# A change to a kernel

A Trainium2 kernel in raw Bass. Each change is traced through the code before it is run; then its result is given, and at the end why.

## The inputs

From the reference program:

~~~python
D_MODEL = 2048
BATCH = 1
SEQ = 256
DEPTH = 2
CHUNK = 64
HEAD_DIM = 64
ROPE_THETA = 10000.0
EPS = 1e-6
NEG_INF = -1e30
A_HEADS = 8
A_BACK = 8
REL_CLIP = 128
A_WIDTH = A_HEADS * HEAD_DIM
B_HEADS = 16
B_KV_HEADS = 2
B_GROUP = B_HEADS // B_KV_HEADS
WINDOW = 128
B_BACK = WINDOW // CHUNK - 1
B_WIDTH = B_HEADS * HEAD_DIM
B_KV_WIDTH = B_KV_HEADS * HEAD_DIM
C_HEADS = 4
C_DIM = HEAD_DIM
C_VDIM = 2 * HEAD_DIM
C_WIDTH = C_HEADS * C_VDIM
Q_BLOCK = 128
MIX_WIDTH = A_WIDTH + B_WIDTH + C_WIDTH
IN_COLS = [A_WIDTH, A_WIDTH, A_WIDTH, B_WIDTH, B_KV_WIDTH, B_KV_WIDTH, C_WIDTH, C_WIDTH, C_WIDTH]
IN_WIDTH = sum(IN_COLS)
D_FF = 4 * D_MODEL
kernel_name = "hybrid_chunk_streaming_encoder"
_drawn_inputs = setup_inputs
def setup_inputs(seed: int = 0) -> dict:
    key = jax.random.key(seed)
    ks = jax.random.split(key, 20)
    f32 = jnp.float32
    def nrm(k, shape, scale):
        return jax.random.normal(k, shape, f32) * scale
    def gain(k, shape):
        return 1.0 + 0.02 * jax.random.normal(k, shape, f32)
    L = DEPTH
    return {
        "x": jax.random.normal(ks[0], (BATCH, SEQ, D_MODEL), f32),
        "norm1_g": gain(ks[1], (L, D_MODEL)),
        "w_in": nrm(ks[2], (L, D_MODEL, IN_WIDTH), D_MODEL ** -0.5),
        "a_qnorm_g": gain(ks[3], (L, HEAD_DIM)),
        "a_knorm_g": gain(ks[4], (L, HEAD_DIM)),
        "a_rel_bias": nrm(ks[5], (L, A_HEADS, 2 * REL_CLIP + 1), 0.1),
        "b_qnorm_g": gain(ks[6], (L, HEAD_DIM)),
        "b_knorm_g": gain(ks[7], (L, HEAD_DIM)),
        "b_sinks": nrm(ks[8], (L, B_HEADS), 0.5),
        "c_qnorm_g": gain(ks[9], (L, C_DIM)),
        "c_knorm_g": gain(ks[10], (L, C_DIM)),
        "c_lambda_q1": nrm(ks[11], (L, C_DIM), 0.1),
        "c_lambda_k1": nrm(ks[12], (L, C_DIM), 0.1),
        "c_lambda_q2": nrm(ks[13], (L, C_DIM), 0.1),
        "c_lambda_k2": nrm(ks[14], (L, C_DIM), 0.1),
        "c_subln_g": gain(ks[15], (L, C_VDIM)),
        "w_out": nrm(ks[16], (L, MIX_WIDTH, D_MODEL), MIX_WIDTH ** -0.5),
        "norm2_g": gain(ks[17], (L, D_MODEL)),
        "w_up": nrm(ks[18], (L, D_MODEL, D_FF), D_MODEL ** -0.5),
        "w_down": nrm(ks[19], (L, D_FF, D_MODEL), D_FF ** -0.5),
    }
def setup_inputs(seed=0):
    import zlib
    import numpy as np
    out = dict(_drawn_inputs(seed))
    spreads = {}
    factors = {'norm1_g': 3.223,
     'a_qnorm_g': 8.0,
     'a_knorm_g': 8.0,
     'a_rel_bias': 6.883,
     'b_qnorm_g': 8.0,
     'b_knorm_g': 8.0,
     'b_sinks': 8.0,
     'c_qnorm_g': 5.85,
     'c_knorm_g': 5.398,
     'c_lambda_q1': 4.092,
     'c_lambda_q2': 3.028,
     'c_lambda_k2': 2.67,
     'c_subln_g': 6.217}
    for name, (base, spread) in spreads.items():
        noise = np.random.default_rng([zlib.crc32(name.encode()), seed]).standard_normal(out[name].shape)
        drawn = base * np.exp(spread * noise) if base else spread * noise
        out[name] = __import__('jax').numpy.asarray(drawn.astype(out[name].dtype))
    for name, factor in factors.items():
        out[name] = (out[name] * factor).astype(out[name].dtype)
    return out
~~~

## The kernel

This version passes the check below. Parts that the changes do not touch are left out, as marked.

~~~python
from contextlib import ExitStack
import concourse.bass as bass
import numpy as np
from concourse import mybir
F32 = mybir.dt.float32
F32R = mybir.dt.float32r
I32 = mybir.dt.int32
ALU = mybir.AluOpType
ACT = mybir.ActivationFunctionType
AX_X = mybir.AxisListType.X
P = 128
D = 2048
SEQ = 256
DEPTH = 2
CHUNK = 64
HD = 64
EPS = 1e-6
MASKED = -8e30
RT = SEQ // P
KT = D // P
IN_W = 4352
D_FF = 4 * D
CW = 512
# ... lines 24 to 26 left out
PROJ = [("Cq", 2816, 512), ("Ck", 3328, 512), ("Cv", 3840, 512), ("Bkv", 2560, 256), ("Bq0", 1536, 512),
        ("Bq1", 2048, 512), ("Aq", 0, 512), ("Ak", 512, 512), ("Av", 1024, 512)]
NPROJ = len(PROJ)
UPC = 8
QK = [0, 1, 3, 4, 5, 6, 7]
# ... lines 32 to 38 stand in the diff
LOOP0 = UP0 + 32
LOOPS, LOOP_UNITS = 3, 64
DOWN3 = LOOP0 + LOOPS * LOOP_UNITS
UNITS = DOWN3 + 32
AHEAD = 4
RAWS = 8
# ... lines 45 to 66 stand in the diff
T_STEPS = sorted(T_USE)
T_NUMBER = {s: n for n, s in enumerate(T_STEPS)}
T_USES = len(T_STEPS)
T_BEFORE = 7
PANEL_STEPS = [s for s in T_STEPS if T_USE[s][0] != "qk"]
PANEL_NUMBER = {s: n for n, s in enumerate(PANEL_STEPS)}
PANELS = len(PANEL_STEPS)
PANELS_BEFORE = 6
# ... lines 75 to 83 stand in the diff
R_G1, R_G2, R_AQ, R_AK, R_SUB, ROWS = 0, 32, 64, 66, 68, 70
C_ID, C_MASK, C_MASKB, C_COS, C_SIN, CONSTS = 0, 128, 384, 640, 704, 768
# ... lines 86 to 91 stand in the diff
            c_knorm_g, c_lambda_q1, c_lambda_k1, c_lambda_q2, c_lambda_k2, c_subln_g, w_out, norm2_g, w_up, w_down,
            consts, out):
    with ExitStack() as ctx:
        def sb(name, shape, dt=F32):
            return ctx.enter_context(nc.sbuf_tensor(name, shape, dt))
        def sem(name):
            return ctx.enter_context(nc.semaphore(name))
        x = sb("x", [P, RT, D])
        xt = [sb(f"xt_{h}", [P, KT, SEQ], F32R) for h in ("hi", "lo")]
        ht = [sb(f"ht_{h}", [P, KT, SEQ], F32R) for h in ("hi", "lo")]
        raw_ring = sb("raw_ring", [P, RAWS, 2, CW])
        w_hi = sb("w_hi", [P, AHEAD, 2, CW], F32R)
        w_lo = sb("w_lo", [P, AHEAD, 2, CW], F32R)
        head_in = sb("head_in", [P, RT * CW])
        head_sq = sb("head_sq", [P, RT * CW])
# ... lines 107 to 113 left out
        rows = probs_t[0:ROWS, 0, 0:P]
        junk = probs_t[:, :, :].rearrange("p s n -> p (s n)")[:, 0:CW]
        mixed = sb("mixed", [P, 3, CW])
        panel = sb("panel", [P, 2, 2, SEQ])
        bias_t = sb("bias_t", [P, 8, SEQ])
        const = sb("const", [P, CONSTS])
# ... lines 120 to 122 left out
        par = sb("par", [P, DEPTH, PARS])
        cur = sb("cur", [P, PARS])
        x_sums = sb("x_sums", [P, 2, RT, 4])
        lam = sb("lam", [P, 2 * DEPTH])
# ... lines 127 to 133 stand in the diff
        ps_p = ctx.enter_context(nc.psum_tensor("ps_p", [P, CW], F32))
        ps_v = ctx.enter_context(nc.psum_tensor("ps_v", [P, CW], F32))
# ... lines 136 to 148 stand in the diff
        t_ready = sem("t_ready")
        t_free = sem("t_free")
        scored = sem("scored")
        maxed = sem("maxed")
        exped = sem("exped")
        combined = sem("combined")
        pt_ready = sem("pt_ready")
        pt_copied = sem("pt_copied")
        pv_ready = sem("pv_ready")
        pv_copied = sem("pv_copied")
        mix_ready = sem("mix_ready")
        panel_hi = sem("panel_hi")
        panel_done = sem("panel_done")
        x_squared = sem("x_squared")
        rstd_ready = sem("rstd_ready")
        relu2 = sem("relu2")
        h_hi = sem("h_hi")
# ... lines 166 to 175 stand in the diff
        sp_passed, dve_passed = sem("sp_passed"), sem("dve_passed")
        H_CHUNKS = 16
        class Place:
            def __init__(self, l, i=None):
                self.l, self.i = l, i
            def at(self, per_layer, n, per_turn=0):
                v = self.l * per_layer + n
                return v if self.i is None else v + self.i * per_turn
            def unit(self, u):
                return self.at(UNITS, u, LOOP_UNITS)
            def evictions(self, chunk):
                p = chunk % 2
                return self.at(EVICTIONS[p], before(chunk, p) + 1, LOOP_EVICTIONS)
# ... lines 189 to 231 left out
        def _(sp):
            for c in range(4):
                sp.dma_start(x[:, :, c * CW:(c + 1) * CW],
# ... lines 235 to 241 stand in the diff
            def mix(pl, s):
                chunk, k, cols = proj_or_out(s)
                if s < PU:
                    load(pl, s, w_in, IN_W, pl.l * (D * IN_W) + (k * 2 * P * IN_W + PROJ[chunk][1]), cols)
# ... lines 246 to 251 stand in the diff
                    sp.dma_start(bias_t[0:CHUNK, :, CHUNK:SEQ],
                                 bass.AP(ext_dram.tensor, at, [[1, CHUNK], [EXT, 8], [1, SEQ - CHUNK]])).then_inc(bias_loaded, 16)
                    sp.dma_start(bias_t[CHUNK:P, :, :],
                                 bass.AP(ext_dram.tensor, at, [[1, CHUNK], [EXT, 8], [1, SEQ]])).then_inc(bias_loaded, 16)
            def mlp(pl, s, part, buf, c, k, n):
                i = 0 if pl.i is None else pl.i
                if part == "up":
                    col = (c + (0 if s < LOOP0 else 4)) * CW + i * (4 * CW)
                    load(pl, s, w_up, D_FF, pl.l * (D * D_FF) + k * 2 * P * D_FF + col, CW)
# ... lines 261 to 267 stand in the diff
                load(Place(DEPTH), u, w_in, IN_W, u * 2 * P * IN_W, CW)
            for c in range(4):
                n = CHUNKS - 4 + c
                sp.wait_ge(evicted[n % 2], Place(DEPTH - 1).evictions(n) + 1)
                sp.dma_start(out[0, :, c * CW:(c + 1) * CW].rearrange("(r p) n -> p r n", p=P),
                             x[:, :, c * CW:(c + 1) * CW]).then_inc(stored, 16)
            sp.wait_ge(stored, 16 * 4)
        @block.tensor
        def _(pe):
            def three_passes(out_ap, t_hi, t_lo, m_hi, m_lo, start, stop):
# ... lines 278 to 288 stand in the diff
                                          src[1][:, kt, r * P:(r + 1) * P], w_hi[:, slot, j, 0:cols],
                                          w_lo[:, slot, j, 0:cols], first and j == 0, last and j == 1)
                mm.then_inc(unit_done, 1)
            def up_unit(pl, u, k, chunk):
# ... lines 293 to 299 stand in the diff
                        hi, lo = (w[:, slot, j, f * P:(f + 1) * P] for w in (w_hi, w_lo))
                        kt = 2 * k + j
                        last = k == UPC - 1 and j == 1
                        pe.matmul(o, hi, xt[0][:, kt, :], start=kt == 0 and f % 2 == 0, stop=False, skip_group_check=True)
# ... lines 304 to 312 stand in the diff
            def use_t(pl, s):
                use = T_USE[s]
                if use[0] == "qk":
                    c = use[1]
                    pe.wait_ge(normed, pl.at(len(QK), QK.index(c) + 1))
                    if c == 3:
                        blocks = [head_sq[:, r * SEQ + g * P:r * SEQ + (g + 1) * P] for g in range(2) for r in range(RT)]
                    else:
                        blocks = [head_in[:, use[2] * CW + b * P:use[2] * CW + (b + 1) * P] for b in range(4)]
# ... lines 322 to 401 left out
            def mlp(pl, s, part, buf, c, k, n):
                if part == "up":
                    if s < LOOP0 and c == 0:
                        pe.wait_ge(panel_done, pl.at(PANELS, PANELS_BEFORE + FIRST_X2 + k + 1))
                    up_unit(pl, s, k, n)
                else:
                    if k == 0 and c % 4 == 0:
                        done = (4 if s >= DOWN3 else 0) + 2 * (buf + 1) + (8 if s >= DOWN3 else 0)
                        pe.wait_ge(h_done, pl.at(H_CHUNKS, done, 4))
                    rows_unit(pl, s, ht, (8 * buf + 2 * k, 8 * buf + 2 * k + 1), n, k == 0, k == 3, CW)
# ... lines 412 to 424 stand in the diff
        def _(act):
            def split_hi(pl, u, cols=CW):
                act.wait_ge(raw_loaded[u % RAWS], pl.at(16 * UNITS // RAWS, 16 * (u // RAWS + 1), 16 * LOOP_UNITS // RAWS))
                act.wait_ge(unit_done, pl.unit(u + 1))
                act.copy(w_hi[:, u % AHEAD, :, 0:cols], raw_ring[:, u % RAWS, :, 0:cols]).then_inc(hi_ready, 1)
            def hi_of_panel(pl, s, n=None):
                if n is None:
                    n, use, wait = pl.at(PANELS, PANELS_BEFORE + PANEL_NUMBER[s]), T_USE[s], None
                    slot = PANEL_NUMBER[s] % 2
                    act.wait_ge(t_free, pl.at(T_USES, T_BEFORE + T_NUMBER[s] + 1))
                    k = use[1]
                    dst = xt[0] if use[0] in ("x1", "x2") else ht[0]
                else:
                    slot, k, dst = n % 2, n, xt[0]
                    act.wait_ge(t_free, n + 2)
                act.copy(dst[:, 2 * k:2 * k + 2, :], panel[:, slot, :, :]).then_inc(panel_hi, 1)
            def square_x(pl, which, c, count, waits):
                for s, v in waits:
                    act.wait_ge(s, v)
                for r in range(RT):
                    if count is not None or r:
                        act.wait_ge(x_squared, r if count is None else count + r)
                    act.activation(junk, x[:, r, c * CW:(c + 1) * CW], ACT.Square,
                                   accum_out=x_sums[:, which, r, c:c + 1]).then_inc(x_squared, 1)
            def evict_proj(pl, c):
                name, _, cols = PROJ[c]
# ... lines 451 to 465 stand in the diff
                act.wait_ge(t_ready, pl.at(T_USES, T_BEFORE + T_NUMBER[s] + 1))
                if c == 3:
                    act.copy(kb_t[:, :, :], ps_t[:, :]).then_inc(t_free, 1)
                    return
                dst = qk_t[{0: 0, 1: 1, 4: 2, 5: 1, 6: 0, 7: 1}[c]][:, :, r * P:(r + 1) * P]
                src = ps_t[:, :].rearrange("p (b q) -> p b q", b=4)
                if c == 7:
                    act.activation(dst, src, ACT.Copy, scale=cur[:, A_GAIN:A_GAIN + 1]).then_inc(t_free, 1)
                else:
                    act.copy(dst, src).then_inc(t_free, 1)
            def exponentials(pl, j):
                act.wait_ge(maxed, pl.at(JOBS, j + 2))
                s = probs[:, j % 3, :]
                act.activation(s[:, 0:P], s[:, 0:P], ACT.Exp, bias=neg_max[:, j, 0:1], scale=-1.0,
                               accum_out=sums[:, j, 0:1])
                last = act.activation(s[:, P:3 * P], s[:, P:3 * P], ACT.Exp, bias=neg_max[:, j, 1:2], scale=-1.0,
                                      accum_out=sums[:, j, 1:2])
                if 8 <= j < 24:
                    h = j - 8
                    last = act.activation(sink_e[:, h, :], neg_max[:, j, :], ACT.Exp, bias=cur[:, SINK + h:SINK + h + 1])
                last.then_inc(exped, 1)
            def copy_values(pl, f):
# ... lines 488 to 491 left out
                else:
                    q = (f - 4) // 4
                    dst = mixed[:, QUARTER_SLOT[q], :].rearrange("p (r h d) -> p r h d", r=RT, h=4)[:, :, f % 4, :]
                    src = ps_v[:, 0:P].rearrange("p (r d) -> p r d", r=RT)
                act.copy(dst, src).then_inc(pv_copied, 1)
            def mix(pl, s):
# ... lines 498 to 501 left out
                if s in EXPS_X2:
                    c = EXPS_X2[s]
# ... lines 504 to 511 stand in the diff
                    copy_qk(pl, s)
                if s - 1 in PANEL_NUMBER:
                    hi_of_panel(pl, s - 1)
            def activations(pl, s, part, c, k, n):
                if part == "up" and k == UPC - 1:
                    act.wait_ge(unit_done, pl.unit(s + 1 + AHEAD))
                    act.activation(mlp_t[c % 2][:, :], acc[:, 2 * (n % 2):2 * (n % 2) + 2, :].rearrange("p b n -> p (b n)"),
                                   ACT.Relu).then_inc(evicted[n % 2], 1)
# ... lines 520 to 524 left out
            def mlp(pl, s, part, buf, c, k, n):
# ... lines 526 to 530 left out
                if s in EXPS_X1_LATE:
                    cc = EXPS_X1_LATE[s]
                    m = CHUNKS - 4 + cc
# ... lines 534 to 540 stand in the diff
                for half in range(2):
                    act.dma_start(rows[row:row + DEPTH, half * HD:(half + 1) * HD], g).then_inc(rows_loaded, 16)
            act.dma_start(rows[R_SUB:R_SUB + DEPTH, :], c_subln_g).then_inc(rows_loaded, 16)
            act.dma_start(head_sq[0:DEPTH * 8, 0:RB], a_rel_bias.rearrange("l h n -> (l h) n")).then_inc(rel_loaded, 16)
            for n, g in enumerate((c_lambda_q1, c_lambda_k1, c_lambda_q2, c_lambda_k2)):
                act.dma_start(head_in[:, n * P:(n + 1) * P], bass.AP(g.tensor, 0, [[0, P], [1, P]])).then_inc(misc_loaded, 16)
            for n, g in enumerate((c_qnorm_g, c_knorm_g, b_knorm_g, b_qnorm_g)):
                act.dma_start(gains[:, :, n, :], bass.AP(g.tensor, 0, [[0, P], [HD, DEPTH], [1, HD]])).then_inc(misc_loaded, 16)
# ... lines 549 to 565 stand in the diff
        def _(dve):
            links = [0]
            def link(ins):
                links[0] += 1
                ins.then_inc(dve_chain, 1)
                dve.wait_ge(dve_chain, links[0])
            def split_lo(pl, u, cols=CW):
                dve.wait_ge(hi_ready, pl.unit(u + 1))
                dve.tensor_tensor(w_lo[:, u % AHEAD, :, 0:cols], raw_ring[:, u % RAWS, :, 0:cols],
                                  w_hi[:, u % AHEAD, :, 0:cols].bitcast(F32), ALU.subtract).then_inc(split_done, 1)
            def rsqrt(dst, sq, n, scale):
                v, a, y = (small[:, i, 0:n] for i in range(3))
                link(dve.tensor_scalar(v, sq, scale, EPS, ALU.mult, ALU.add))
                link(dve.tensor_scalar(a.bitcast(I32), v.bitcast(I32), 1, None, ALU.logical_shift_right))
                link(dve.tensor_scalar(y.bitcast(I32), a.bitcast(I32), -1.0, float(0x5F3759DF), ALU.mult, ALU.add))
                for turn in range(3):
                    link(dve.tensor_tensor(a, y, y, ALU.mult))
                    link(dve.scalar_tensor_tensor(a, a, -0.5, v, ALU.mult, ALU.mult))
# ... lines 584 to 590 stand in the diff
                    kind, k, g = use[0], use[1], cur
                    col = {"x1": G1 if s < PU else G1_NEXT, "x2": G2}.get(kind)
                    if col is not None:
                        gain = g[:, col + 2 * k:col + 2 * k + 2]
                    else:
                        col = SUBLN if kind == "mixC" else ONE
                        gain = bcast(g[:, col:col + 1], [P, 2])
                    dve.wait_ge(panel_done, pl.at(PANELS, PANELS_BEFORE + PANEL_NUMBER[s] - 1))
# ... lines 599 to 608 stand in the diff
                    use, slot = T_USE[s], PANEL_NUMBER[s] % 2
                    dve.wait_ge(panel_hi, pl.at(PANELS, PANELS_BEFORE + PANEL_NUMBER[s] + 1))
                    hi, lo = xt if use[0] in ("x1", "x2") else ht
                    k = use[1]
                else:
                    slot, k, (hi, lo) = n % 2, n, xt
                    dve.wait_ge(panel_hi, n + 1)
                dve.tensor_tensor(lo[:, 2 * k:2 * k + 2, :], panel[:, slot, :, :], hi[:, 2 * k:2 * k + 2, :].bitcast(F32),
                                  ALU.subtract).then_inc(panel_done, 1)
            def row_norm(pl, which):
# ... lines 619 to 621 left out
                if which == 0:
                    rsqrt(small[:, 4, 0:RT], tot, RT, 1.0 / D)
                    dve.tensor_copy(rstd[:, 0, :], small[:, 4, 0:RT]).then_inc(rstd_ready, 1)
                else:
                    rsqrt(small[:, 4, 0:RT], tot, RT, 1.0 / D)
# ... lines 627 to 633 stand in the diff
                rsqrt(small[:, 4, 0:n], small[:, 5, 0:n], n, 1.0 / HD)
            def head_norm(pl, c):
                if c in ROPED:
                    dve.wait_ge(roped, pl.at(len(ROPED), ROPED.index(c) + 1))
                if c == 3:
                    for r in range(RT):
                        src = head_in[:, r * P:(r + 1) * P].rearrange("p (g d) -> p g d", g=2).unsqueeze(2).to_broadcast([P, 2, 2, HD])
                        f = small[:, 4, 2 * r:2 * r + 2].unsqueeze(2).unsqueeze(3).to_broadcast([P, 2, 2, HD])
                        dst = head_sq[:, r * SEQ:(r + 1) * SEQ].rearrange("p (g t d) -> p g t d", g=2, t=2)
                        last = dve.tensor_tensor(dst, src, f, ALU.mult)
# ... lines 644 to 647 left out
            def mask_and_max(pl, j):
# ... lines 649 to 652 left out
                for r, (lo, n) in enumerate(((0, P), (P, SEQ))):
                    if j < 24:
                        col = C_MASK if j < 8 or r == 0 else C_MASKB
                        add = const[:, col + SEQ - n:col + SEQ]
                    else:
                        add = bass.AP(bias_t[:, :, :].tensor, (j - 24) * SEQ + n - 1, [[8 * SEQ, P], [-1, n]])
                    first = BIG if not 8 <= j < 24 else cur[:, NSINK + j - 8:NSINK + j - 7]
                    last = dve.tensor_tensor_reduce(probs[:, j % 3, lo:lo + n], ps_s[:, lo:lo + n], add, -0.125, first,
                                                    ALU.add, ALU.min, neg_max[:, j, r:r + 1])
                last.then_inc(maxed, 1)
# ... lines 663 to 677 stand in the diff
                dve.tensor_copy(probs_t[:, f % 2, :], ps_p[:, 0:3 * P]).then_inc(pt_copied, 1)
            def post_c(pl):
                dve.wait_ge(pv_copied, pl.at(FILLS, 5))
                for r in range(RT):
# ... lines 682 to 690 stand in the diff
                f = 4 + 4 * q
                dve.wait_ge(pv_copied, pl.at(FILLS, f + 5))
# ... lines 693 to 696 left out
                link(dve.reciprocal(small[:, 3, 0:8].rearrange("p (r h) -> p h r", r=RT), den))
                v = mixed[:, QUARTER_SLOT[q], :].rearrange("p (g d) -> p g d", d=HD)
# ... lines 699 to 705 stand in the diff
                if s == 2:
                    row_norm(pl, 0)
# ... lines 708 to 732 left out
            def mlp(pl, s, part, buf, c, k, n):
# ... lines 734 to 753 left out
                if late is not None:
# ... lines 755 to 757 left out
                    dve.tensor_tensor(ht[1][:, v, :].rearrange("p k n -> p (k n)"), mlp_t[q % 2][:, :],
                                      ht[0][:, v, :].bitcast(F32).rearrange("p k n -> p (k n)"), ALU.subtract).then_inc(h_done, 1)
# ... lines 760 to 763 left out
            dve.sem_inc(split_done, RAWS)
            dve.sem_inc(maxed, 1)
# ... lines 766 to 808 stand in the diff
                layer_steps(dve, l, mix, mlp)
                dve.sem_clear(dve_chain)
        @block.gpsimd
        def _(pool):
            links = [0]
            def link(ins):
                links[0] += 1
                ins.then_inc(pool_chain, 1)
                pool.wait_ge(pool_chain, links[0])
            def rope_tables(l):
                half = HD // 2
                cos, sin = (const[:, k:k + RT * half].rearrange("p (r d) -> p r d", r=RT) for k in (C_COS, C_SIN))
                for t in range(4):
                    for lo in (0, half):
# ... lines 823 to 825 left out
                        last = pool.tensor_tensor(rope_s[:, t, :, lo:lo + half], sin, other, ALU.mult)
                link(last)
            def chunk(l, c):
# ... lines 829 to 839 stand in the diff
                b = head_sq[:, 0:n].rearrange("p (r h d) -> p r h d", r=RT, h=heads)
                def table(rope, lo, m):
                    return rope[:, t, :, lo:lo + m].unsqueeze(2).to_broadcast([P, RT, heads, m])
                pool.wait_ge(summed, pl.at(len(QK), QK.index(c) + 1))
                pool.tensor_tensor(b[:, :, :, 0:half], a[:, :, :, half:HD], table(rope_s, 0, half), ALU.mult)
                link(pool.tensor_tensor(b[:, :, :, half:HD], a[:, :, :, 0:half], table(rope_s, half, half), ALU.mult))
# ... lines 846 to 857 stand in the diff
        "w_down"]
def _constants():
# ... lines 860 to 885 left out
~~~

## The check

Each version is built for the chip and then run in the instruction-level simulator with its race detector on. The run must end, and the outputs must be finite and agree with the reference within bounds. A version can fail by a data race, a semaphore race, a deadlock, NaN or inf, wrong values, a read of memory that it has not written, or a refusal by the build. The simulator fills memory that was never written with NaN and refuses most reads of bytes that still belong to an earlier tile.

## Change 1, to the kernel above

~~~diff
--- before.py
+++ after.py
@@ -32,7 +32,7 @@
 ROPED = [0, 1, 3, 4, 5]
 PU = NPROJ * UPC
 PAIRS_CB, PAIRS_A = [6, 7, 2, 3, 4, 5], [0, 1]
-OUT = ([(c, k) for c in (0, 1) for k in PAIRS_CB] + [(c, k) for c in (0, 1) for k in PAIRS_A]
+OUT = ([(c, k) for c in (0, 1) for k in PAIRS_CB] + [(c, k) for k in PAIRS_A for c in (0, 1)]
        + [(c, k) for c in (2, 3) for k in PAIRS_CB + PAIRS_A])
 OUT_LAST = {c: PU + max(i for i, u in enumerate(OUT) if u[0] == c) for c in range(4)}
 UP0 = PU + len(OUT)
@@ -45,22 +45,25 @@
 CHUNKS = NPROJ + 4 + 48
 EVICTIONS = [(CHUNKS + 1) // 2, CHUNKS // 2]
 LOOP_EVICTIONS = 6
+POOL_UNITS = list(range(58, 92, 3))
+VECTOR_SPLITS = UNITS - len(POOL_UNITS)
 JOBS = 32
-SCORES = {**{24 + j: j for j in range(8)}, **{48 + j: 8 + j for j in range(16)}, **{70 + j: 24 + j for j in range(8)}}
-COMBINE = {26 + 2 * h: h for h in range(4)}
+SCORES = {**{24 + 2 * j: j for j in range(8)}, **{48 + j: 8 + j for j in range(16)}, **{70 + j: 24 + j for j in range(8)}}
+EXPS = {s + 1: j for s, j in SCORES.items()}
+COMBINE = {28 + 4 * h: h for h in range(4)}
 FILLS = 28
-PROBS_T = {**{27 + 2 * h: h for h in range(4)}, **{50 + j: 4 + j for j in range(16)}, **{72 + j: 20 + j for j in range(8)}}
-VALUES = {s + 1: f for s, f in PROBS_T.items()}
-POST_C = 35
-QUARTERS = {**{55 + 4 * q: q for q in range(4)}, 77: 4, 81: 5}
+PROBS_T = {**{29 + 4 * h: h for h in range(4)}, **{50 + j: 4 + j for j in range(16)}, **{72 + j: 20 + j for j in range(8)}}
+VALUES = {s + 2: f for s, f in PROBS_T.items()}
+POST_C = 44
+QUARTERS = {**{56 + 4 * q: q for q in range(4)}, 78: 4, 82: 5}
 QUARTER_SLOT = [2, 0, 1, 2, 0, 1]
 T_USE = {1: ("x1", 6), 2: ("x1", 7), 13: ("qk", 0, 0), 14: ("qk", 0, 1), 21: ("qk", 1, 0), 22: ("qk", 1, 1),
-         37: ("qk", 3, 0), 38: ("mixC", 6), 39: ("mixC", 7), 45: ("qk", 4, 0), 46: ("qk", 4, 1), 53: ("qk", 5, 0),
-         54: ("qk", 5, 1), 57: ("mix", 2), 59: ("qk", 6, 0), 60: ("qk", 6, 1), 61: ("mix", 3), 65: ("mix", 4),
-         67: ("qk", 7, 0), 68: ("qk", 7, 1), 69: ("mix", 5), 79: ("mix", 0), 83: ("mix", 1)}
+         37: ("qk", 3, 0), 45: ("qk", 4, 0), 46: ("qk", 4, 1), 47: ("mixC", 6), 48: ("mixC", 7), 53: ("qk", 5, 0),
+         54: ("qk", 5, 1), 58: ("mix", 2), 59: ("qk", 6, 0), 60: ("qk", 6, 1), 62: ("mix", 3), 66: ("mix", 4),
+         67: ("qk", 7, 0), 68: ("qk", 7, 1), 70: ("mix", 5), 80: ("mix", 0), 84: ("mix", 1)}
 for _c in range(4):
     for _n in range(2):
-        T_USE[OUT_LAST[_c] + 2 + _n] = ("x2", 2 * _c + _n)
+        T_USE[OUT_LAST[_c] + 2 + _n + (1 if _c == 1 else 0)] = ("x2", 2 * _c + _n)
 for _c in range(3):
     for _n in range(2):
         T_USE[DOWN3 + 16 + 4 * _c + 3 + 2 + _n] = ("x1", 2 * _c + _n)
@@ -75,9 +78,9 @@
 PANEL_OF_MIX = {T_USE[s][1]: n for n, s in enumerate(PANEL_STEPS) if T_USE[s][0] in ("mix", "mixC")}
 FIRST_X2 = min(n for n, s in enumerate(PANEL_STEPS) if T_USE[s][0] == "x2")
 MIX_SOURCES = {6: 0, 7: 0, 2: 1, 3: 2, 4: 3, 5: 4, 0: 5, 1: 6}
-NORM_STEP = {c: 8 * c + 7 + d for c, d in ((0, 5), (1, 5), (3, 5), (4, 5), (5, 5), (6, 3), (7, 3))}
+NORM_STEP = {c: 8 * c + 7 + d for c, d in ((0, 5), (1, 5), (3, 5), (4, 5), (5, 5), (6, 2), (7, 2))}
 NORM_AT = {s: c for c, s in NORM_STEP.items()}
-STATS_AT = {8 * c + 7 + 2: c for c in QK}
+STATS_AT = {8 * c + 7 + 1: c for c in QK}
 EXPS_X1, EXPS_X2 = 0, {OUT_LAST[c] + 1: c for c in range(4)}
 EXPS_X1_LATE = {DOWN3 + 16 + 4 * c + 4: c for c in range(3)}
 G1, G1_NEXT, G2, A_GAIN, SUBLN, NLAM, SINK, NSINK, ONE, PARS = 0, 16, 32, 48, 49, 50, 51, 67, 83, 84
@@ -86,6 +89,8 @@
 BIG = 3.0e38
 def lam_init(layer):
     return 0.8 - 0.6 * float(np.exp(-0.3 * layer))
+def vector_splits(n):
+    return n - sum(u < n for u in POOL_UNITS)
 def before(n, parity):
     return (n + 1) // 2 if parity == 0 else n // 2
 def encoder(nc, x_in, norm1_g, w_in, a_qnorm_g, a_knorm_g, a_rel_bias, b_qnorm_g, b_knorm_g, b_sinks, c_qnorm_g,
@@ -127,7 +132,7 @@
         neg_max = sb("neg_max", [P, JOBS, RT])
         sums = sb("sums", [P, JOBS, RT])
         sink_e = sb("sink_e", [P, 16, RT])
-        small = sb("small", [P, 6, 16])
+        small = sb("small", [P, 7, 16])
         rstd = sb("rstd", [P, 2, RT])
         acc = ctx.enter_context(nc.psum_tensor("acc", [P, 4, CW], F32))
         ps_s = ctx.enter_context(nc.psum_tensor("ps_s", [P, CW], F32))
@@ -136,13 +141,14 @@
         ps_t = ctx.enter_context(nc.psum_tensor("ps_t", [P, CW], F32))
         ext_dram = nc.dram_tensor("ext_bias", (DEPTH, 8, EXT), F32, kind="Internal").ap()
         ident = const[:, C_ID:C_ID + P]
+        start_banks = [acc[:, 2, :], acc[:, 3, :], ps_s[:, :], ps_p[:, :], ps_v[:, :], ps_t[:, :]]
         raw_loaded = [sem(f"raw_loaded{i}") for i in range(RAWS)]
         hi_ready = sem("hi_ready")
         split_done = sem("split_done")
+        pool_split = sem("pool_split")
         unit_done = sem("unit_done")
         evicted = [sem("evicted0"), sem("evicted1")]
         proj_out = sem("proj_out")
-        squared = sem("squared")
         summed = sem("summed")
         roped = sem("roped")
         normed = sem("normed")
@@ -166,10 +172,9 @@
         h_done = sem("h_done")
         bias_loaded = sem("bias_loaded")
         x_loaded = [sem(f"x_loaded{c}") for c in range(4)]
-        rows_loaded, misc_loaded, rel_loaded = sem("rows_loaded"), sem("misc_loaded"), sem("rel_loaded")
+        const_loaded, rows_loaded, misc_loaded, rel_loaded = (sem(f"{n}_loaded") for n in ("const", "rows", "misc", "rel"))
         lam_dot, lam_exp = sem("lam_dot"), sem("lam_exp")
         ext_ready, ext_stored = sem("ext_ready"), sem("ext_stored")
-        par_ready = sem("par_ready")
         cur_ready = sem("cur_ready")
         dve_chain, pool_chain = sem("dve_chain"), sem("pool_chain")
         stored = sem("stored")
@@ -235,7 +240,10 @@
                              x_in[0, :, c * CW:(c + 1) * CW].rearrange("(r p) n -> p r n", p=P)).then_inc(x_loaded[c], 16)
             def load(pl, u, w, width, offset, cols):
                 at = sp.snap(offset)
-                sp.wait_ge(split_done, pl.unit(u + 1))
+                if u - RAWS in POOL_UNITS:
+                    sp.wait_ge(pool_split, pl.at(len(POOL_UNITS), POOL_UNITS.index(u - RAWS) + 1))
+                else:
+                    sp.wait_ge(split_done, pl.at(VECTOR_SPLITS, vector_splits(u - RAWS + 1) + RAWS, LOOP_UNITS))
                 sp.sem_inc(sp_passed, 1)
                 sp.dma_start(raw_ring[:, u % RAWS, :, 0:cols],
                              bass.AP(w.tensor, at, [[width, P], [P * width, 2], [1, cols]])).then_inc(raw_loaded[u % RAWS], 16)
@@ -246,6 +254,7 @@
                 else:
                     load(pl, s, w_out, D, pl.l * (D * D) + (k * 2 * P * D + (chunk - NPROJ) * CW), cols)
                 if s == 40:
+                    sp.wait_ge(ext_stored, 16)
                     at = sp.snap(pl.l * (8 * EXT) + 1 + CHUNK)
                     sp.wait_ge(maxed, pl.at(JOBS, 1))
                     sp.sem_inc(sp_passed, 1)
@@ -261,7 +270,6 @@
                 else:
                     row = (buf + (0 if s < DOWN3 else 2 * LOOPS)) * (D_FF // 8) + k * 2 * P
                     load(pl, s, w_down, D, pl.l * (D_FF * D) + i * (2 * (D_FF // 8) * D) + (row * D + (c % 4) * CW), CW)
-            sp.wait_ge(ext_stored, 16)
             with sp.Fori(0, DEPTH) as l:
                 layer_steps(sp, l, mix, mlp)
             for u in range(AHEAD):
@@ -278,11 +286,16 @@
                 pe.matmul(out_ap, t_hi, m_hi, start=start, stop=False, skip_group_check=True)
                 pe.matmul(out_ap, t_hi, m_lo, start=False, stop=False, skip_group_check=True)
                 return pe.matmul(out_ap, t_lo, m_hi, start=False, stop=stop, skip_group_check=True)
+            def unit_is_split(pl, u):
+                if u in POOL_UNITS:
+                    pe.wait_ge(pool_split, pl.at(len(POOL_UNITS), POOL_UNITS.index(u) + 1))
+                else:
+                    pe.wait_ge(split_done, pl.at(VECTOR_SPLITS, vector_splits(u + 1) + RAWS, LOOP_UNITS))
             def rows_unit(pl, u, src, kts, chunk, first, last, cols):
                 slot, p = u % AHEAD, chunk % 2
                 if first:
                     pe.wait_ge(evicted[p], pl.evictions(chunk))
-                pe.wait_ge(split_done, pl.unit(u + 1 + RAWS))
+                unit_is_split(pl, u)
                 for j, kt in enumerate(kts):
                     for r in range(RT):
                         mm = three_passes(acc[:, 2 * p + r, 0:cols], src[0][:, kt, r * P:(r + 1) * P],
@@ -293,7 +306,7 @@
                 slot, p = u % AHEAD, chunk % 2
                 if k == 0:
                     pe.wait_ge(evicted[p], pl.evictions(chunk))
-                pe.wait_ge(split_done, pl.unit(u + 1 + RAWS))
+                unit_is_split(pl, u)
                 for j in range(2):
                     for f in range(4):
                         o = acc[:, 2 * p + f // 2, (f % 2) * SEQ:(f % 2 + 1) * SEQ]
@@ -304,9 +317,9 @@
                         pe.matmul(o, hi, xt[1][:, kt, :], start=False, stop=False, skip_group_check=True)
                         mm = pe.matmul(o, lo, xt[0][:, kt, :], start=False, stop=last, skip_group_check=True)
                 mm.then_inc(unit_done, 1)
-            def transposes(blocks):
+            def transposes(blocks, bank=ps_t):
                 for n, b in enumerate(blocks):
-                    mm = pe.transpose(ps_t[:, n * P:(n + 1) * P], b, ident)
+                    mm = pe.transpose(bank[:, n * P:(n + 1) * P], b, ident)
                 mm.then_inc(t_ready, 1)
             def x_panel(k):
                 return [x[:, r, kt * P:(kt + 1) * P] for kt in (2 * k, 2 * k + 1) for r in range(RT)]
@@ -412,13 +425,12 @@
                 if s in T_USE:
                     use_t(pl, s)
             pe.sem_inc(unit_done, AHEAD)
-            pe.wait_ge(misc_loaded, 16 * 10)
+            pe.wait_ge(const_loaded, 16)
             pe.wait_ge(rows_loaded, 16 * 7)
-            pe.transpose(ps_t[:, 0:ROWS], rows, const[0:ROWS, C_ID:C_ID + ROWS]).then_inc(t_ready, 1)
+            pe.transpose(acc[:, 0, 0:ROWS], rows, const[0:ROWS, C_ID:C_ID + ROWS]).then_inc(t_ready, 1)
             for k in range(PANELS_BEFORE):
                 pe.wait_ge(x_loaded[k // 2], 16)
-                pe.wait_ge(t_free, k + 1)
-                transposes(x_panel(k))
+                transposes(x_panel(k), start_banks[k])
             with pe.Fori(0, DEPTH) as l:
                 layer_steps(pe, l, mix, mlp)
         @block.scalar
@@ -451,15 +463,19 @@
                 p = c % 2
                 act.wait_ge(unit_done, pl.unit(8 * c + 8 + AHEAD))
                 if c == 0:
+                    act.wait_ge(ext_stored, 16)
                     act.wait_ge(rstd_ready, pl.at(2, 1))
                 for r in range(RT):
                     scale = rstd[:, 0, r:r + 1]
                     if name == "Bkv":
+                        act.activation(head_sq[:, r * P:(r + 1) * P], acc[:, 2 * p + r, 0:P], ACT.Square, scale=scale)
                         act.activation(head_in[:, r * P:(r + 1) * P], acc[:, 2 * p + r, 0:P], ACT.Copy, scale=scale)
                         dst, src = v_b[:, r, :], acc[:, 2 * p + r, P:2 * P]
                     else:
                         dst = v_ca[:, r, :] if name in ("Cv", "Av") else head_in[:, r * CW:(r + 1) * CW]
                         src = acc[:, 2 * p + r, :]
+                        if name not in ("Cv", "Av"):
+                            act.activation(head_sq[:, r * CW:(r + 1) * CW], src, ACT.Square, scale=scale)
                     act.activation(dst, src, ACT.Copy, scale=scale).then_inc(proj_out if r == 0 else evicted[p], 1)
             def copy_qk(pl, s):
                 _, c, r = T_USE[s]
@@ -504,8 +520,8 @@
                     square_x(pl, 1, c, pl.at(16, 8 + 2 * c), [(evicted[(NPROJ + c) % 2], pl.evictions(NPROJ + c) + 1)])
                 if s < PU and s % UPC == UPC - 1:
                     evict_proj(pl, s // UPC)
-                if s in SCORES:
-                    exponentials(pl, SCORES[s])
+                if s in EXPS:
+                    exponentials(pl, EXPS[s])
                 if s in VALUES:
                     copy_values(pl, VALUES[s])
                 if s in T_USE and T_USE[s][0] == "qk":
@@ -534,7 +550,7 @@
                     square_x(pl, 0, cc, pl.at(16, 16 + 2 * cc), [(evicted[m % 2], pl.evictions(m) + 1)])
                 if s - 1 in PANEL_NUMBER:
                     hi_of_panel(pl, s - 1)
-            act.dma_start(const[:, :], consts).then_inc(misc_loaded, 16)
+            act.dma_start(const[:, :], consts).then_inc(const_loaded, 16)
             for g, row in ((norm1_g, R_G1), (norm2_g, R_G2)):
                 act.dma_start(rows[row:row + DEPTH * KT, :], g.rearrange("l (k p) -> (l k) p", p=P)).then_inc(rows_loaded, 16)
             for g, row in ((a_qnorm_g, R_AQ), (a_knorm_g, R_AK)):
@@ -549,17 +565,17 @@
             act.dma_start(par[:, :, SINK:SINK + 16],
                           bass.AP(b_sinks.tensor, 0, [[0, P], [16, DEPTH], [1, 16]])).then_inc(misc_loaded, 16)
             act.sem_inc(pv_copied, 1)
+            start = Place(0)
+            for n in range(PANELS_BEFORE):
+                if n < AHEAD:
+                    split_hi(start, n)
+                hi_of_panel(start, None, n)
+            for c in range(3):
+                square_x(start, 0, c, 2 * c if c else None, [(x_loaded[c], 16)])
             act.wait_ge(ext_ready, 1)
             act.dma_start(ext_dram.rearrange("l h n -> (l h) n"), head_sq[0:DEPTH * 8, 0:EXT]).then_inc(ext_stored, 16)
             act.wait_ge(lam_dot, 1)
             act.activation(lam[:, :], lam[:, :], ACT.Exp).then_inc(lam_exp, 1)
-            start = Place(0)
-            for n in range(PANELS_BEFORE):
-                hi_of_panel(start, None, n)
-                if n < AHEAD:
-                    split_hi(start, n)
-            for c in range(3):
-                square_x(start, 0, c, 2 * c if c else None, [(x_loaded[c], 16)])
             with act.Fori(0, DEPTH) as l:
                 layer_steps(act, l, mix, mlp)
         @block.vector
@@ -584,7 +600,7 @@
                     link(dve.scalar_tensor_tensor(y if turn < 2 else dst, a, 1.5, y, ALU.add, ALU.mult))
             def panel_v(pl, s, n=None):
                 if n is None:
-                    use, slot = T_USE[s], PANEL_NUMBER[s] % 2
+                    use, slot, bank = T_USE[s], PANEL_NUMBER[s] % 2, ps_t[:, :]
                     dve.wait_ge(t_ready, pl.at(T_USES, T_BEFORE + T_NUMBER[s] + 1))
                     if s == PANEL_STEPS[0]:
                         dve.wait_ge(cur_ready, pl.l + 1)
@@ -599,10 +615,11 @@
                 else:
                     slot = n % 2
                     dve.wait_ge(t_ready, n + 2)
+                    bank = start_banks[n]
                     gain = par[:, 0, G1 + 2 * n:G1 + 2 * n + 2]
                     if n >= 2:
                         dve.wait_ge(panel_done, n - 1)
-                dve.tensor_tensor(panel[:, slot, :, :], ps_t[:, :].rearrange("p (k q) -> p k q", k=2),
+                dve.tensor_tensor(panel[:, slot, :, :], bank.rearrange("p (k q) -> p k q", k=2),
                                   gain.unsqueeze(2).to_broadcast([P, 2, SEQ]), ALU.mult).then_inc(t_free, 1)
             def panel_lo(pl, s, n=None):
                 if n is None:
@@ -627,7 +644,7 @@
                     dve.tensor_tensor(rstd[:, 1, :], small[:, 4, 0:RT], small[:, 4, 0:RT], ALU.mult).then_inc(rstd_ready, 1)
             def head_sums(pl, c):
                 n = 4 if c == 3 else 16
-                dve.wait_ge(squared, pl.at(len(QK), QK.index(c) + 1))
+                dve.wait_ge(evicted[c % 2], pl.evictions(c) + 1)
                 dve.tensor_reduce(small[:, 5, 0:n], head_sq[:, 0:n * HD].rearrange("p (g d) -> p g d", d=HD), AX_X,
                                   ALU.add).then_inc(summed, 1)
                 dve.wait_ge(summed, pl.at(len(QK), QK.index(c) + 1))
@@ -663,15 +680,15 @@
             def combine(pl, h):
                 j = 2 * h
                 dve.wait_ge(exped, pl.at(JOBS, j + 2))
-                f = small[:, 5, 0:4].rearrange("p (m r) -> p m r", m=2)
+                f = small[:, 6, 0:4].rearrange("p (m r) -> p m r", m=2)
                 link(dve.reciprocal(f, sums[:, j:j + 2, :]))
-                link(dve.tensor_scalar(small[:, 5, 2:4], small[:, 5, 2:4], cur[:, NLAM:NLAM + 1], None, ALU.mult))
+                link(dve.tensor_scalar(small[:, 6, 2:4], small[:, 6, 2:4], cur[:, NLAM:NLAM + 1], None, ALU.mult))
                 a, b = probs[:, j % 3, :], probs[:, (j + 1) % 3, :]
                 parts = ((0, P), (P, 3 * P))
-                dve.tensor_scalar(b[:, 0:P], b[:, 0:P], small[:, 5, 2:3], None, ALU.mult)
-                link(dve.tensor_scalar(b[:, P:3 * P], b[:, P:3 * P], small[:, 5, 3:4], None, ALU.mult))
+                dve.tensor_scalar(b[:, 0:P], b[:, 0:P], small[:, 6, 2:3], None, ALU.mult)
+                link(dve.tensor_scalar(b[:, P:3 * P], b[:, P:3 * P], small[:, 6, 3:4], None, ALU.mult))
                 for r, (lo, hi) in enumerate(parts):
-                    last = dve.scalar_tensor_tensor(a[:, lo:hi], a[:, lo:hi], small[:, 5, r:r + 1], b[:, lo:hi], ALU.mult, ALU.add)
+                    last = dve.scalar_tensor_tensor(a[:, lo:hi], a[:, lo:hi], small[:, 6, r:r + 1], b[:, lo:hi], ALU.mult, ALU.add)
                 last.then_inc(combined, 1)
             def copy_probs(pl, f):
                 dve.wait_ge(pt_ready, pl.at(FILLS, f + 1))
@@ -682,9 +699,9 @@
                     for h in range(4):
                         v = mixed[:, r, h * P:(h + 1) * P]
                         last = dve.tensor_tensor_reduce(probs[:, :, :].rearrange("p s n -> p (s n)")[:, (4 * r + h) * P:(4 * r + h + 1) * P], v, v, 1.0, 0.0,
-                                                        ALU.mult, ALU.add, small[:, 5, r * 4 + h:r * 4 + h + 1])
+                                                        ALU.mult, ALU.add, small[:, 6, r * 4 + h:r * 4 + h + 1])
                 link(last)
-                rsqrt(small[:, 3, 0:8], small[:, 5, 0:8], 8, 1.0 / P)
+                rsqrt(small[:, 3, 0:8], small[:, 6, 0:8], 8, 1.0 / P)
                 v = mixed[:, 0:2, :].rearrange("p r (h d) -> p (r h) d", h=4)
                 dve.tensor_tensor(v, v, small[:, 3, 0:8].unsqueeze(2).to_broadcast([P, 8, P]), ALU.mult).then_inc(mix_ready, 1)
             def quarter(pl, q):
@@ -699,7 +716,8 @@
                 dve.tensor_tensor(v, v, small[:, 3, 0:8].unsqueeze(2).to_broadcast([P, 8, HD]), ALU.mult).then_inc(mix_ready, 1)
             def mix(pl, s):
                 u = s + AHEAD
-                split_lo(pl, u, PROJ[u // UPC][2] if u < PU else CW)
+                if u not in POOL_UNITS:
+                    split_lo(pl, u, PROJ[u // UPC][2] if u < PU else CW)
                 if s == 0:
                     dve.tensor_copy(cur[:, :], par[:, pl.l, :]).then_inc(cur_ready, 1)
                     dve.wait_ge(cur_ready, pl.l + 1)
@@ -766,43 +784,50 @@
             dve.sem_inc(pt_copied, 1)
             dve.memset(bias_t[0:CHUNK, :, 0:CHUNK], MASKED)
             dve.memset(par[:, :, ONE:ONE + 1], 1.0)
+            dve.wait_ge(const_loaded, 16)
+            dve.wait_ge(t_ready, 1)
+            dve.tensor_copy(par[:, 0, G1:G1 + KT], acc[:, 0, R_G1:R_G1 + KT]).then_inc(t_free, 1)
+            dve.wait_ge(t_free, 1)
+            start = Place(0)
+            panel_v(start, None, 0)
+            split_lo(start, 0)
+            for l in range(DEPTH):
+                nxt = min(l + 1, DEPTH - 1)
+                if l:
+                    dve.tensor_copy(par[:, l, G1:G1 + KT], acc[:, 0, R_G1 + l * KT:R_G1 + (l + 1) * KT])
+                dve.tensor_copy(par[:, l, G1_NEXT:G1_NEXT + KT], acc[:, 0, R_G1 + nxt * KT:R_G1 + (nxt + 1) * KT])
+                dve.tensor_copy(par[:, l, G2:G2 + KT], acc[:, 0, R_G2 + l * KT:R_G2 + (l + 1) * KT])
+                link(dve.tensor_copy(par[:, l, A_GAIN:A_GAIN + 1], acc[:, 0, R_AQ + l:R_AQ + l + 1]))
+                dve.tensor_tensor(par[:, l, A_GAIN:A_GAIN + 1], acc[:, 0, R_AK + l:R_AK + l + 1], par[:, l, A_GAIN:A_GAIN + 1], ALU.mult)
+                last = dve.tensor_scalar(par[:, l, SUBLN:SUBLN + 1], acc[:, 0, R_SUB + l:R_SUB + l + 1], 1.0 - lam_init(l), None, ALU.mult)
+            link(last)
+            for c in range(4):
+                dve.wait_ge(x_loaded[c], 16)
+            dve.sem_inc(evicted[0], 1)
+            for n in range(PANELS_BEFORE):
+                if n:
+                    panel_v(start, None, n)
+                panel_lo(start, None, n)
+                if 0 < n < AHEAD:
+                    split_lo(start, n)
+                if n == 1:
+                    dve.wait_ge(t_free, 3)
+                    dve.sem_inc(evicted[1], 1)
             dve.wait_ge(rel_loaded, 16)
             link(dve.tensor_scalar(head_sq[0:DEPTH * 8, 0:RB], head_sq[0:DEPTH * 8, 0:RB], 8.0, None, ALU.mult))
             dve.tensor_copy(head_sq[0:DEPTH * 8, RB:EXT], bcast(head_sq[0:DEPTH * 8, RB - 1:RB], [DEPTH * 8, EXT - RB])).then_inc(ext_ready, 1)
-            dve.wait_ge(misc_loaded, 16 * 10)
+            dve.wait_ge(misc_loaded, 16 * 9)
             for l in range(DEPTH):
                 for m in range(2):
                     a, b = (head_in[:, n * P + l * HD:n * P + (l + 1) * HD] for n in (2 * m, 2 * m + 1))
                     last = dve.tensor_tensor_reduce(head_in[:, CW + (2 * l + m) * HD:CW + (2 * l + m + 1) * HD], a, b, 1.0, 0.0,
                                                     ALU.mult, ALU.add, lam[:, 2 * l + m:2 * l + m + 1])
             last.then_inc(lam_dot, 1)
-            link(dve.tensor_scalar(par[:, :, NSINK:NSINK + 16], par[:, :, SINK:SINK + 16], -1.0, None, ALU.mult))
-            dve.wait_ge(t_ready, 1)
-            for l in range(DEPTH):
-                nxt = min(l + 1, DEPTH - 1)
-                dve.tensor_copy(par[:, l, G1:G1 + KT], ps_t[:, R_G1 + l * KT:R_G1 + (l + 1) * KT])
-                dve.tensor_copy(par[:, l, G1_NEXT:G1_NEXT + KT], ps_t[:, R_G1 + nxt * KT:R_G1 + (nxt + 1) * KT])
-                dve.tensor_copy(par[:, l, G2:G2 + KT], ps_t[:, R_G2 + l * KT:R_G2 + (l + 1) * KT])
-                link(dve.tensor_copy(par[:, l, A_GAIN:A_GAIN + 1], ps_t[:, R_AQ + l:R_AQ + l + 1]))
-                link(dve.tensor_tensor(par[:, l, A_GAIN:A_GAIN + 1], ps_t[:, R_AK + l:R_AK + l + 1], par[:, l, A_GAIN:A_GAIN + 1], ALU.mult))
-                last = dve.tensor_scalar(par[:, l, SUBLN:SUBLN + 1], ps_t[:, R_SUB + l:R_SUB + l + 1], 1.0 - lam_init(l), None, ALU.mult)
-            last.then_inc(t_free, 1)
-            dve.wait_ge(t_free, 1)
+            dve.tensor_scalar(par[:, :, NSINK:NSINK + 16], par[:, :, SINK:SINK + 16], -1.0, None, ALU.mult)
             dve.wait_ge(lam_exp, 1)
             for l in range(DEPTH):
                 link(dve.scalar_tensor_tensor(par[:, l, NLAM:NLAM + 1], lam[:, 2 * l + 1:2 * l + 2], -lam_init(l),
                                               lam[:, 2 * l:2 * l + 1], ALU.add, ALU.subtract))
-            start = Place(0)
-            for n in range(PANELS_BEFORE):
-                panel_v(start, None, n)
-                panel_lo(start, None, n)
-                if n < AHEAD:
-                    split_lo(start, n)
-            dve.wait_ge(x_loaded[3], 16)
-            for c in range(3):
-                dve.wait_ge(x_loaded[c], 16)
-            dve.sem_inc(evicted[0], 1)
-            dve.sem_inc(evicted[1], 1)
             dve.sem_clear(dve_chain)
             with dve.Fori(0, DEPTH) as l:
                 links[0] = 0
@@ -829,11 +854,7 @@
                 heads = 2 if c == 3 else 8
                 n = RT * heads * HD
                 pl = Place(l)
-                pool.wait_ge(evicted[c % 2], pl.evictions(c) + 1)
                 v = head_in[:, 0:n]
-                pool.tensor_tensor(head_sq[:, 0:n], v, v, ALU.mult).then_inc(squared, 1)
-                if c not in ROPED:
-                    return
                 t = {0: 0, 1: 1, 3: 2, 4: 3, 5: 3}[c]
                 half = HD // 2
                 a = v.rearrange("p (r h d) -> p r h d", r=RT, h=heads)
@@ -846,12 +867,18 @@
                 link(pool.tensor_tensor(a, a, table(rope_c, 0, HD), ALU.mult))
                 pool.tensor_tensor(a[:, :, :, 0:half], a[:, :, :, 0:half], b[:, :, :, 0:half], ALU.subtract)
                 pool.tensor_tensor(a[:, :, :, half:HD], a[:, :, :, half:HD], b[:, :, :, half:HD], ALU.add).then_inc(roped, 1)
-            pool.wait_ge(misc_loaded, 16 * 10)
+            pool.wait_ge(const_loaded, 16)
+            pool.wait_ge(misc_loaded, 16 * 9)
             with pool.Fori(0, DEPTH) as l:
                 links[0] = 0
                 rope_tables(l)
-                for c in QK:
+                for c in ROPED:
                     chunk(l, c)
+                pl = Place(l)
+                for n, u in enumerate(POOL_UNITS):
+                    pool.wait_ge(hi_ready, pl.unit(u + 1))
+                    pool.tensor_tensor(w_lo[:, u % AHEAD, :, :], raw_ring[:, u % RAWS, :, :],
+                                       w_hi[:, u % AHEAD, :, :].bitcast(F32), ALU.subtract).then_inc(pool_split, 1)
                 pool.sem_clear(pool_chain)
 _INS = ["x", "norm1_g", "w_in", "a_qnorm_g", "a_knorm_g", "a_rel_bias", "b_qnorm_g", "b_knorm_g", "b_sinks", "c_qnorm_g",
         "c_knorm_g", "c_lambda_q1", "c_lambda_k1", "c_lambda_q2", "c_lambda_k2", "c_subln_g", "w_out", "norm2_g", "w_up",
~~~

### Trace

1. Hunks in order.
 - `OUT`: the A pairs of chunks 0 and 1 interleave.
 - `POOL_UNITS`, `SCORES`, `EXPS`, `COMBINE`, `PROBS_T`, `VALUES`, `QUARTERS` and `T_USE` set new steps, slots and counts.
 - `NORM_STEP` and `STATS_AT` move earlier; `vector_splits` is new.
 - `small` gains row 6; `start_banks`, `pool_split` and `const_loaded` are new; `squared` and `par_ready` go.
 - SP: `load` waits on two counters, and `ext_stored` moves to step 40.
 - PE: `unit_is_split`, `bank`, and start transposes into six banks plus `acc` bank 0.
 - ACT: squares into `head_sq`, exponentials one step later, start reordered.
 - DVE: `head_sums` waits `evicted`, row 6 replaces row 5 in `combine` and `post_c`, pool units are skipped, start reordered.
 - Pool: no squaring; 12 splits after the ropes.

2. Unit numbers. The A units become s=84 (0,0), 85 (1,0), 86 (0,1), 87 (1,1). `OUT_LAST` is 86, 87, 95, 103 and `UP0` is 104. The x2 steps are 88, 89, then 87+2+1=90 and 91, then 97, 98, 105, 106: no key collides. Chunks 9 and 10 have opposite parity, so they use different `acc` halves. Mix panel 0 (step 80) precedes unit 84, and panel 1 (step 84) precedes unit 86.

3. Do the split counters agree? `POOL_UNITS` is 58, 61, ..., 91: 12 units, so `VECTOR_SPLITS` = 360-12 = 348. Load u=5 in layer 1 needs old unit 357 split: 8 + 358 - 12 = 354. The wait is 348 + vector_splits(-2) + 8 = 354. Load u=66 needs unit 58: `pool_split` 12l+1. Load u=67 needs unit 59: 60-1+8 = 67 in layer 0, exact. A loop unit such as 140 needs 141-12+8 plus 64 per turn. `Place(DEPTH)` loads wait 696+u+1, also exact. Both counters have one producer engine after the initial increment.

4. Is the Pool split ordered? It waits `hi_ready` ≥ `pl.unit(u + 1)`. ACT posts that after `raw_loaded` and `unit_done` for u-4, so slot u%4 of `w_lo` is free. PE waits `pool_split` before reading, and SP before reusing the raw slot. All operands are SBUF, and units from 58 on have 512 columns. Pool reaches unit 58 after chunk 5's rope, which needs DVE step 48; nothing there waits on unit 58. Closed.

5. Can ACT's `head_sq` write meet an old reader? Evictions of QK chunks are at steps 7, 15, 31, 39, 47, 55, 63. The chunk before each is transposed at 13/14, 21/22, 37, 45/46, 53/54, 59/60, and `copy_qk` waits `t_ready` on ACT itself. Chunk 3's blocks in `head_sq` are read at step 37, before eviction 39. Pool's rope reads precede `roped`, then `normed`, PE and ACT. For chunk 0, `act.wait_ge(ext_stored, 16)` covers the bias store, and ACT has passed `lam_dot` for `head_in`. DVE reads after `evicted[c % 2]` ≥ `evictions(c) + 1`; Pool overwrites `head_sq` after `summed`. Bkv squares fill columns 0..255, which are the 4 groups of 64 that are reduced.

6. Start, PE against DVE. Rows go to `acc` bank 0, panels to `acc` banks 2 and 3, then `ps_s`, `ps_p`, `ps_v`, `ps_t`. The Trainium skill's PSUM page counts collisions by bank and quadrant; each DVE read waits `t_ready` n+2 for its own bank. Bank 0 is released by `evicted[0]` after `link(last)`. Banks 2 and 3 are released by `evicted[1]` after `t_free` ≥ 3 (rows, panel 0, panel 1). `ps_s` gets scores at step 24, long after the `panel_done` counts that gate projections. The total of `t_ready` stays 7 = `T_BEFORE`.

7. Start, cycle check. SP loads on the early `split_done` increment of 8. ACT does `split_hi(0)`, then waits `t_free` 2. DVE does the gain copy, `panel_v(0)` (`t_free` 2), `split_lo(0)`, `panel_lo(0)`. For n=1: `panel_v`, `panel_lo`, `split_lo` against ACT's `split_hi`, hi. No cycle. After that DVE produces `ext_ready` and `lam_dot`, and ACT answers with the store and `lam_exp`. Does `junk` overwrite `rows`, both in `probs_t`? ACT squares after `hi_of_panel` waited `t_free`, which follows the rows transpose. Closed. `misc_loaded` counts 4+4+1 = 9 DMAs, matching `16 * 9`.

8. `probs` slots for C. Job j is masked at 24+2j and exponentiated at 25+2j. `combine` h at 28+4h reads jobs 2h and 2h+1; transposition is at 29+4h. Job 3 (step 30) reuses slot 0 after step 29; job 5 (34) reuses slot 2 after 33; job 7 (38) reuses slot 1 after 37; job 9 (49) reuses slot 0 after 41. For B from job 11 on, job n's slot was transposed one step earlier. The steps are consistent; the opening waits of `mask_and_max` are left out.

9. `probs_t` has two slots, `f % 2`, and `copy_probs` waits only `pt_ready` f+1. For B, fill f is transposed at 46+f and its values now come at 48+f. Does the copy of fill 6 (step 52) overwrite slot 0 while PE still reads fill 4 (values also at step 52)? Formerly values of fill 4 were at step 51. If PE issues values before the transposes in one step, `pt_ready` for fill 6 follows the value matmuls, since matmuls complete in order by the Trainium skill's TensorE page. If transposes come first, DVE may overwrite early: a data race. That PE order is left out, so this stays open.

10. `mixed` and quarters. Quarter 0 needs fills 4..7, copied by 55, and runs at 56; its panel is at 58. The others run at 60, 64, 68, 78, 82, with panels at 62, 66, 70, 80, 84. Slot 2 is refilled at 64 after panel 58; slot 0 at 56 after mixC 47/48, and at 74 after 62; slot 1 at 60, and at 78 after 66. `post_c` at 44 follows the last C value at 43.

11. `small`. Statistics now fall in row 5 at 8c+8 with factors in row 4 until 8c+12 (8c+9 for chunks 6 and 7); `combine` and `post_c` use row 6, written before being read by linked instructions. Row 3 is for `post_c`, quarters and `row_norm`'s `tot`. No overlap arises.

12. Adjacent transposes. Step 58's panel precedes qk 59: PE needs `t_free` from DVE step 58, while ACT copies qk 59 before hi of 58. DVE's low half waits for ACT but the `panel_v` that frees `ps_t` comes before it. No cycle is visible. At step 40 SP's `ext_stored` wait precedes the bias DMA.

13. Weighing. All printed counters, banks and start handshakes close. The riskiest new access is the `probs_t` copy of step 9, which two-step values make safe only if PE issues values before new transposes; `copy_probs` supplies no guard of its own. No certain fault is found, so a pass is forecast, with a data race as the main alternative.

Verdict before the run: it passes the check (chance of passing: 66 in 100).

### Result

The version passed the check.

## Why change 1 passed

A near version failed with a data race:

~~~text
RaceCondition: Single-core race (core 0)
WRITE(small) without proper synchronization with prior op READ(small) which is DVE instruction #155, but this WRITE is only synchronized with DVE instructions through #154.
Prior Instruction I-10413 : DVE TensorScalarPtr wait:S[dve_chain]>=43 out=[dt.float32@probs_set+768:[[1152, 128], [1, 128]]] in=[dt.float32@probs_set+768:[[1152, 128], [1, 128]], dt.float32@small_set+80:[[96, 128], [1, 1]], dt.float32@probs_set:[[1152, 128], [1, 128]]] op0=AluOpType.mult reverse0=False op1=AluOpType.add reverse1=False apply_transpose=False is_tensor_scalar_addr=False is_scalar_tensor_tensor=True is_tensor_tensor_scan=False negate_second_output=False 
[cut]
~~~

From that version to this one (the hunks that bear on the fault; one other is left out):

~~~diff
--- before.py
+++ after.py
@@ -133,5 +133,5 @@
         sums = sb("sums", [P, JOBS, RT])
         sink_e = sb("sink_e", [P, 16, RT])
-        small = sb("small", [P, 6, 16])
+        small = sb("small", [P, 7, 16])
         rstd = sb("rstd", [P, 2, RT])
         acc = ctx.enter_context(nc.psum_tensor("acc", [P, 4, CW], F32))
@@ -681,13 +681,13 @@
                 j = 2 * h
                 dve.wait_ge(exped, pl.at(JOBS, j + 2))
-                f = small[:, 5, 0:4].rearrange("p (m r) -> p m r", m=2)
+                f = small[:, 6, 0:4].rearrange("p (m r) -> p m r", m=2)
                 link(dve.reciprocal(f, sums[:, j:j + 2, :]))
-                link(dve.tensor_scalar(small[:, 5, 2:4], small[:, 5, 2:4], cur[:, NLAM:NLAM + 1], None, ALU.mult))
+                link(dve.tensor_scalar(small[:, 6, 2:4], small[:, 6, 2:4], cur[:, NLAM:NLAM + 1], None, ALU.mult))
                 a, b = probs[:, j % 3, :], probs[:, (j + 1) % 3, :]
                 parts = ((0, P), (P, 3 * P))
-                dve.tensor_scalar(b[:, 0:P], b[:, 0:P], small[:, 5, 2:3], None, ALU.mult)
-                link(dve.tensor_scalar(b[:, P:3 * P], b[:, P:3 * P], small[:, 5, 3:4], None, ALU.mult))
+                dve.tensor_scalar(b[:, 0:P], b[:, 0:P], small[:, 6, 2:3], None, ALU.mult)
+                link(dve.tensor_scalar(b[:, P:3 * P], b[:, P:3 * P], small[:, 6, 3:4], None, ALU.mult))
                 for r, (lo, hi) in enumerate(parts):
-                    last = dve.scalar_tensor_tensor(a[:, lo:hi], a[:, lo:hi], small[:, 5, r:r + 1], b[:, lo:hi], ALU.mult, ALU.add)
+                    last = dve.scalar_tensor_tensor(a[:, lo:hi], a[:, lo:hi], small[:, 6, r:r + 1], b[:, lo:hi], ALU.mult, ALU.add)
                 last.then_inc(combined, 1)
             def copy_probs(pl, f):
~~~

The new schedule could most easily break in `small`. `STATS_AT` now gives 8c+8, so chunks 3 and 4 take their sums at steps 32 and 40; `COMBINE` is 28, 32, 36, 40. Both fall in the same Vector steps. `combine` ends with `last.then_inc(combined, 1)`, not `link`, so its last scalar reads are not waited on by Vector before `head_sums` writes `small[:, 5, 0:n]`.

The near version kept those scalars in row 5. Its message names the reader: `small_set+80` is row 5 (5×16), output at `probs_set+768` is slot 2 (2×384), second input slot 0. That is `combine` with h=1, r=0, at step 32. The writer is cut off; likely it is the `tensor_reduce` of chunk 3's `head_sums`, issued after `combine`; that order is left out. `small[:, 6, r:r + 1]` with the seventh row removes the shared bytes.

Before the change the steps differed: `combine` at 26 to 32, sums of chunk 3 at 33, where `copy_probs` also waits `pt_ready`, likely behind `combined`.

The rule, from the message: a Vector instruction's write must be synchronized with an earlier Vector compute instruction's read of the same bytes, even though both are on one engine.

The trace in hindsight. The forecast was right. Step 11 decided it: statistics in row 5, `combine` in row 6. It did not set steps 32 and 40 against `COMBINE`, nor note that the last reads go unlinked, so it passed the fix without seeing the hazard; step 13 ranked the `probs_t` copy as riskiest instead. Step 11 also left unchecked row 6 being rewritten by the next `combine`: by `PROBS_T`, `copy_probs` at 29, 33 and 37 (and at 41, before `post_c`) waits `pt_ready` in between, likely behind `combined`; its call and Tensor's wait are left out. Step 9's doubt is settled for the simulator only: no race was reported, so Tensor's left-out order is likely values first. Step 8 rested on the left-out opening of `mask_and_max`, step 6 partly on unseen projection waits. A run on a chip: not run.

To carry over. When steps of a schedule move, list which helpers now share a step on one engine, and check each shared scratch row for a last read that signals another semaphore but is not waited on before the next write.
